# A change to a kernel

A Trainium2 kernel in raw Bass. Each change is traced through the code before it is run; then its result is given, and at the end why.

## The inputs

From the reference program:

~~~python
D_MODEL = 1024
BATCH = 1
SEQ = 256
DEPTH = 1
N_MEM = 256
HEAD_DIM = 64
FOX_HEADS = D_MODEL // HEAD_DIM
FOX_W = FOX_HEADS * HEAD_DIM
SB_HEADS = D_MODEL // HEAD_DIM
SB_W = SB_HEADS * HEAD_DIM
LRU_W = D_MODEL
LRU_BLOCKS = D_MODEL // HEAD_DIM
LRU_BW = LRU_W // LRU_BLOCKS
LRU_CONV = 4
LRU_C = 8.0
MEM_HEADS = 4
MEM_HD = D_MODEL // MEM_HEADS
MEM_W = MEM_HEADS * MEM_HD
N_BRANCH = 4
BRANCH_W = D_MODEL
D_FF = ((8 * D_MODEL // 3 + 255) // 256) * 256
FFN_CONV = 3
Q_BLOCK = 128
EPS = 1e-6
N_IN = 3 * FOX_W + FOX_HEADS + 2 * LRU_W + 3 * SB_W + MEM_W + N_BRANCH * D_MODEL
DEPTH_2 = 2
GRID_W = 64
CTX_LEN = 256
BRANCH_W_2 = 512
NA_HEADS = 8
NA_DH = BRANCH_W_2 // NA_HEADS
NA_WIN_R = 8
NA_WIN_C = 16
DA_HEADS = 4
DA_DH = 64
DA_VD = 2 * DA_DH
DA_QK = DA_HEADS * 2 * DA_DH
GM_GROUPS = 4
GM_CHUNK = 128
GM_GW = BRANCH_W_2 // GM_GROUPS
N_BRANCH_2 = 3
N_EXPERTS = 16
EC_CAPACITY = 2
EXPERT_FF = 1024
ROPE_THETA = 10000.0
ROPE_AXIS = DA_DH // 2
N_MOD = 6
def setup_inputs(seed=0):
    out = dict(first_inputs(seed))
    for name, value in second_inputs(seed + 1).items():
        if name != "x":
            out[name + "_2"] = value
    return out
def setup_inputs(seed=0):
    import zlib
    import numpy as np
    out = dict(_drawn_inputs(seed))
    spreads = {}
    factors = {'attn_norm_g': 5.416,
     'mem_norm_g': 8.0,
     'fox_q_norm_g': 8.0,
     'fox_k_norm_g': 8.0,
     'lru_conv_b': 4.619,
     'lru_b_a': 21.411,
     'lru_b_x': 8.0,
     'mem_q_norm_g': 8.0,
     'mem_k_norm_g': 8.0,
     'b_gate': 8.0,
     'ffn_norm_g': 4.198,
     'ffn_conv_b': 8.0,
     'g_norm1_2': 3.32,
     'g_norm2_2': 4.277,
     'na_rpb_2': 25.742,
     'da_lam_q1_2': 7.172,
     'da_lam_k1_2': 8.0,
     'da_lam_q2_2': 5.335,
     'da_lam_k2_2': 43.196,
     'da_subln_g_2': 25.078,
     'gm_ln_g_2': 5.86,
     'gm_ln_b_2': 8.0,
     'gm_b_s_2': 3.535}
    for name, (base, spread) in spreads.items():
        noise = np.random.default_rng([zlib.crc32(name.encode()), seed]).standard_normal(out[name].shape)
        drawn = base * np.exp(spread * noise) if base else spread * noise
        out[name] = jnp.asarray(drawn.astype(out[name].dtype))
    for name, factor in factors.items():
        out[name] = (out[name] * factor).astype(out[name].dtype)
    return out
~~~

## The kernel

This version passes the check below. Parts that the changes do not touch are left out, as marked.

~~~python
from contextlib import ExitStack, contextmanager
import numpy as np
import concourse.bass as bass
from concourse import mybir
F32 = mybir.dt.float32
F32R = mybir.dt.float32r
ACT = mybir.ActivationFunctionType
ALU = mybir.AluOpType
AX = mybir.AxisListType
P = 128
D = 1024
DC = D // P
T = 256
TT = T // P
HD = 64
HEADS = D // HD
FF = 2816
FC = FF // P
LAYERS = 2
BW = 512
BC = BW // P
NA_HEADS = BW // HD
EXPERTS = 16
CAP = 2 * T // EXPERTS
MODC = 6 * DC
GRID = 64
# ... lines 27 to 35 stand in the diff
WK_WORDS = 20736
CONSTS = {}
_at = 0
for _name, _n in (("ident", P), ("tri", P), ("ones", P), ("swap", P), ("causal", 2 * T),
                  ("sb_add", 2 * T), ("sb_neg", 2 * T), ("cos", T), ("sin", T), ("before", 2 * T),
                  ("slots", CAP), ("head_sum", DC * 16), ("row_sum", 4 * 16)):
    CONSTS[_name] = (_at, _at + _n)
    _at += _n
N_CONST = _at
PAR1 = {}
_at = 0
for _name, _n in (("attn_g", DC), ("mem_g", DC), ("ffn_g", DC), ("fox_q_g", 1), ("fox_k_g", 1),
                  ("mem_q_g", 2), ("mem_k_g", 2), ("conv_w", 4 * DC), ("conv_b", DC), ("b_a", DC),
                  ("b_x", DC), ("lam", DC), ("b_gate", 4 * DC), ("ffn_w", 3 * FC), ("ffn_b", FC),
                  ("b_forget", 1), ("w_forget", DC * 16)):
    PAR1[_name] = (_at, _at + _n)
    _at += _n
N_PAR1 = _at
PAR2 = {}
_at = 0
for _name, _n in (("b_ada", MODC), ("g1", DC), ("g2", DC), ("subln", 1), ("b_s", 4), ("lam_q", 2),
                  ("lam_k", 2), ("w_router", DC * 16), ("g_final", DC), ("c", DC * 2)):
    PAR2[_name] = (_at, _at + _n)
    _at += _n
N_PAR2 = _at
N_PAR = max(N_PAR1, N_PAR2)
TILE = DC * 512
STREAM_WORDS = (6 + 4 + 6 + 6 + 16 + 2 + FC // 2) * TILE + FC * D \
    + LAYERS * ((12 + 8) * TILE + 3 * 2 * (TILE + BC * 512) + (2 + 6 * EXPERTS) * TILE)
N_SLOTS = STREAM_WORDS // WORDS + 2
assert STREAM_WORDS % WORDS == 0
ADA_PIECES = 12 * TILE // PIECE
EXPERT_PIECES = 6 * TILE // PIECE
PIECES = STREAM_WORDS // PIECE
LAYER_PIECES = (PIECES - ((6 + 4 + 6 + 6 + 16 + 2 + FC // 2) * TILE + FC * D) // PIECE) // LAYERS
RAW = np.zeros(PIECES + 64, bool)
for _l in range(LAYERS):
    _lo = PIECES - (LAYERS - _l) * LAYER_PIECES
    RAW[_lo:_lo + ADA_PIECES] = True
    RAW[_lo + LAYER_PIECES - EXPERTS * EXPERT_PIECES:_lo + LAYER_PIECES] = True
RAW_BEFORE = np.concatenate([[0], np.cumsum(RAW)])
assert ADA_PIECES % 8 == 0 and EXPERT_PIECES % 8 == 0
class Cursor:
    def __init__(self, who):
        self.who = who
        self.p = 0
        self.s = 0
        self.g = 0
        self.i = None
        self.pieces_per = 0
        self.banks_per = 0
        self.rounds = {}
        self.stage = 0
    def base(self, kind):
        return self.rounds.get(kind, 0)
    def add(self, kind, n):
        self.rounds[kind] = self.base(kind) + n
    def piece_use(self, piece, k=0, unit=1, period=4):
        v = unit * (piece // period + k)
        return v if self.i is None else v + self.i * (unit * (self.pieces_per // period))
    def split_use(self, piece, k=0):
        v = (piece - int(RAW_BEFORE[piece])) // 4 + k
        return v if self.i is None else v + self.i * (self.pieces_per // 4)
    def bank(self):
        return self.g % NB
    def bank_use(self, k=0):
        v = self.g // NB + k
        return v if self.i is None else v + self.i * self.banks_per
def one(i):
    return slice(i, i + 1) if isinstance(i, int) else bass.ds(i, 1)
def span(i, n):
    return slice(i * n, i * n + n) if isinstance(i, int) else bass.ds(i * n, n)
def build(nc, a, out):
    ctx = ExitStack()
    with ctx:
        sb = lambda name, shape: ctx.enter_context(nc.sbuf_tensor(name, shape, F32))
        sem = lambda name: ctx.enter_context(nc.semaphore(name))
        with ExitStack() as place:
            ring = place.enter_context(nc.sbuf_tensor("ring", [P, R, WORDS], F32))
            WK = place.enter_context(nc.sbuf_tensor("WK", [P, WK_WORDS], F32))
        ring_lo = ctx.enter_context(nc.sbuf_tensor("ring_lo", [P, R, WORDS], F32R))
        WKR = ctx.enter_context(nc.sbuf_tensor("WKR", [P, WK_WORDS], F32R))
        piece_hi = ctx.enter_context(nc.sbuf_tensor("piece_hi", [P, 4, PIECE], F32R))
        A = ctx.enter_context(nc.sbuf_tensor("A", [P, 2, DC, 2 * T], F32R))
        AH, AL = A[:, 0], A[:, 1]
        XT = sb("XT", [P, DC, 2 * T])
        const = sb("const", [P, N_CONST])
        sel = sb("sel", [16, 16, P])
        head_sel = sb("head_sel", [16, DC, P])
        par = sb("par", [P, N_PAR])
        MOD = sb("MOD", [P, MODC, 2])
        gmod = sb("gmod", [P, DC, 2])
        small = sb("small", [P, 64])
        rowst = sb("rowst", [16, 2 * T])
        ps = ctx.enter_context(nc.psum_tensor("ps", [P, 8, 512], F32))
        def cst(name):
            lo, hi = CONSTS[name]
            return const[:, lo:hi]
        def p1(name, c=0, n=1):
            lo = PAR1[name][0] + c
            return par[:, lo:lo + n]
        def p2(name, c=0, n=1):
            lo = PAR2[name][0] + c
            return par[:, lo:lo + n]
        ident = cst("ident")
        ones = cst("ones")
        def wk(at, *shape):
            n = int(np.prod(shape))
            v = WK[:, at:at + n]
            if len(shape) == 1:
                return v
            names = "abcd"[:len(shape)]
            return v.rearrange(f"p ({' '.join(names)}) -> p {' '.join(names)}",
                               **{x: s for x, s in zip(names[1:], shape[1:])})
        def f32(x):
            return x.bitcast(F32)
        landed = [sem(f"landed{s}") for s in range(R)]
        hi_done = [sem(f"hi_done{j}") for j in range(4)]
        lo_done = [sem(f"lo_done{j}") for j in range(4)]
        piece_used = [sem(f"piece_used{j}") for j in range(4)]
        bank_full = [sem(f"bank_full{b}") for b in range(NB)]
        bank_free = [sem(f"bank_free{b}") for b in range(NB)]
        stage_done = sem("stage_done")
        loads = sem("loads")
        first_loads = sem("first_loads")
        const_load = sem("const_load")
        stored = sem("stored")
        act_step = sem("act_step")
        dve_step = sem("dve_step")
        pool_step = sem("pool_step")
        att_scores = sem("att_scores")
        att_nmax = sem("att_nmax")
        att_read = sem("att_read")
        att_exp = sem("att_exp")
        att_probs = sem("att_probs")
        att_turned = sem("att_turned")
        att_copied = sem("att_copied")
        att_y = sem("att_y")
        att_saved = sem("att_saved")
        sb_y = sem("sb_y")
        sb_saved = sem("sb_saved")
        sb_z = sem("sb_z")
        sb_abs = sem("sb_abs")
        sb_ln = sem("sb_ln")
        sb_l = sem("sb_l")
        sb_incl = sem("sb_incl")
        sb_logw = sem("sb_logw")
        sb_w = sem("sb_w")
        norm_sq = sem("norm_sq")
        norm_sd = sem("norm_sd")
        norm_r = sem("norm_r")
        x_hi = sem("x_hi")
        x_lo = sem("x_lo")
        y_hi = sem("y_hi")
        y_lo = sem("y_lo")
        moe_h = sem("moe_h")
        moe_g = sem("moe_g")
        moe_silu = sem("moe_silu")
        moe_hid = sem("moe_hid")
        moe_turned = sem("moe_turned")
        moe_copied = sem("moe_copied")
        moe_y = sem("moe_y")
        moe_saved = [sem(f"moe_saved{h}") for h in range(2)]
        lam_prod = sem("lam_prod")
        lru_xc = sem("lru_xc")
        lru_ri = sem("lru_ri")
        lru_gates = sem("lru_gates")
        lru_a = sem("lru_a")
        lru_om = sem("lru_om")
        lru_root = sem("lru_root")
        fox_z = sem("fox_z")
        fox_e = sem("fox_e")
        fox_cum = sem("fox_cum")
        rope_r = sem("rope_r")
        raw_gates = sem("raw_gates")
        silu_c = sem("silu_c")
        split_c = sem("split_c")
        normed = sem("normed")
        ln_var = sem("ln_var")
        ln_sd = sem("ln_sd")
        ln_done = sem("ln_done")
        aff_logits = sem("aff_logits")
        aff_exp = sem("aff_exp")
        affinities = sem("affinities")
        h2_hi = sem("h2_hi")
        h2_lo = sem("h2_lo")
        onehot = sem("onehot")
        no_context = sem("no_context")
        conv_done = sem("conv_done")
        silu_done = sem("silu_done")
        gate_used = sem("gate_used")
        looped = [att_scores, att_nmax, att_read, att_exp, att_probs, att_turned, att_copied,
                  att_y, att_saved, sb_y, sb_saved, sb_z, sb_abs, sb_ln, sb_l,
                  sb_incl, sb_logw, sb_w]
        class Steps:
            def __init__(self, eng, sem):
                self.eng, self.sem, self.n, self.i, self.per = eng, sem, 0, None, 0
            def __call__(self, ins):
                ins.then_inc(self.sem, 1)
                self.n += 1
# ... lines 236 to 242 stand in the diff
                if steps:
                    steps.i, steps.per, s0 = i, steps_per, steps.n
                yield i
            assert cur.p - p0 == pieces and cur.g - g0 == banks, (cur.p - p0, cur.g - g0)
            if steps:
                assert steps.n - s0 == steps_per, steps.n - s0
                steps.n += steps_per * (n - 1)
                steps.i = None
            cur.p += pieces * (n - 1)
            cur.s = cur.p + ahead
            cur.g += banks * (n - 1)
            cur.i = None
        def barrier(eng, cur):
            eng.drain().then_inc(stage_done, 1)
# ... lines 257 to 270 stand in the diff
            cur.s += 1
        def next_piece(eng, cur, n=1):
            for _ in range(n):
                cur.p += 1
                if RAW[cur.s]:
                    cur.s += 1
                    continue
                if cur.who == "act":
                    split_hi(eng, cur)
# ... lines 280 to 288 stand in the diff
            ins.then_inc(piece_used[(cur.p - 1) % 4], 1)
        def past_raw(eng, cur, n):
            cur.p += n
            while cur.s < cur.p + AHEAD:
                if RAW[cur.s]:
                    cur.s += 1
                elif cur.who == "act":
                    split_hi(eng, cur)
# ... lines 297 to 303 stand in the diff
        def three(out_, l, r, first, last):
            nc.tensor.matmul(out_, l[0], r[0], start=first, stop=False)
            nc.tensor.matmul(out_, l[0], r[1], start=False, stop=False)
            return nc.tensor.matmul(out_, l[1], r[0], start=False, stop=last)
        def bank_parts(pe, cur, parts, turn=False):
            b = cur.bank()
            if cur.g >= NB:
                pe.wait_ge(bank_free[b], cur.bank_use())
            for rows, at, n, pairs in parts:
                for k, (l, r) in enumerate(pairs):
                    if turn:
                        last = nc.tensor.transpose(ps[0:rows, b, at:at + n], l, r)
                    else:
                        last = nc.tensor.matmul(ps[0:rows, b, at:at + n], l, r,
                                                start=(k == 0), stop=(k == len(pairs) - 1))
            last.then_inc(bank_full[b], 1)
            cur.g += 1
        def read_bank(eng, cur, mine, op, piece=False):
            b = cur.bank()
            if mine:
                eng.wait_ge(bank_full[b], cur.bank_use(1))
                if piece:
                    eng.sem_inc(piece_used[cur.p % 4], 1)
                op(ps[:, b, :]).then_inc(bank_free[b], 1)
            cur.g += 1
            if piece:
                next_piece(eng, cur)
        def skip_fm(eng, cur, banks, kc=DC):
            for j in range(banks):
                read_bank(eng, cur, False, None, piece=(kc == DC or j % 2 == 1))
        def fm_banks(pe, cur, moving, n, banks, kc=DC, ready=None):
            for c in range(banks):
                b = cur.bank()
                if cur.g >= NB:
                    pe.wait_ge(bank_free[b], cur.bank_use())
                for k in range(kc):
                    block = c * kc + k
                    if block % 8 == 0:
                        hi, lo = piece_of(pe, cur)
                    if ready and c == 0:
                        ready(k)
                    at = slice(block % 8 * P, (block % 8 + 1) * P)
                    last = three(ps[:, b, 0:n], (hi[:, at], lo[:, at]), moving(k), k == 0, k == kc - 1)
                    if block % 8 == 7 and k < kc - 1:
                        last.then_inc(piece_used[(cur.p - 1) % 4], 1)
                last.then_inc(bank_full[b], 1)
                cur.g += 1
        def in_a(c0=0):
            return lambda n: lambda k: (AH[:, k, c0:c0 + n], AL[:, k, c0:c0 + n])
        def tm_tile(pe, cur, t0, tt):
            banks = [(cur.g + m) % NB for m in range(tt)]
            for j in range(4):
                hi, lo = piece_of(pe, cur)
                for m in range(tt):
                    if j == 0 and cur.g + m >= NB:
                        pe.wait_ge(bank_free[banks[m]], (cur.g + m) // NB)
                    tok = slice(t0 + m * P, t0 + (m + 1) * P)
                    for q in range(2):
                        k, w = 2 * j + q, slice(q * 512, q * 512 + 512)
                        last = three(ps[:, banks[m], :], (AH[:, k, tok], AL[:, k, tok]), (hi[:, w], lo[:, w]),
                                     k == 0, k == DC - 1)
                    if j == 3:
                        last.then_inc(bank_full[banks[m]], 1)
                if j < 3:
                    last.then_inc(piece_used[(cur.p - 1) % 4], 1)
            cur.g += tt
        def copies(eng, who, cur, dst, banks, n, scale=1.0, func=None, tm=False):
            if tm:
                next_piece(eng, cur, 3)
            for j in range(banks):
                def op(bank, j=j):
                    if who == "act":
                        return nc.scalar.activation(dst(j), bank[:, 0:n], func or ACT.Copy, scale=scale)
                    return nc.vector.tensor_scalar(dst(j), bank[:, 0:n], scale, None, ALU.mult)
                mine = who == "act" if func or j % 2 == 0 else who == "dve"
                read_bank(eng, cur, mine, op, piece=not tm or j == banks - 1)
        def split_x_act(act, cur, groups):
            for src_, hi in groups:
# ... lines 382 to 416 left out
        def att_pe(pe, cur, at):
            nk, n = at["nk"], at["n"]
            kc = nk // P
# ... lines 420 to 434 left out
            def turn(r):
                t = t_of(r, nk)
                pe.wait_ge(att_probs, CREDIT + base + r + 1)
                for j, heads in enumerate(chunks):
                    pe.wait_ge(att_copied, CREDIT + cbase + r * len(chunks) + j)
                    col = 0
                    for a in heads:
                        for k in range(kc):
# ... lines 443 to 468 left out
        def att_act(act, cur, steps, at):
            nk, n = at["nk"], at["n"]
            kc = nk // P
# ... lines 472 to 485 left out
            def copy(r):
                for j, heads in enumerate(chunks):
                    act.wait_ge(att_turned, CREDIT + cbase + r * len(chunks) + j + 1)
                    act.wait_ge(att_y, CREDIT + base + r)
                    words = len(heads) * kc * T
                    if words == 1024 and kc == 4:
# ... lines 492 to 553 left out
        def pair_att(n, nk, q, q0, k, k0, v, v0, y, y0, bias=None, diff=False):
            kc = nk // P
# ... lines 556 to 558 left out
            def pv(r):
                if diff:
                    return [(0, slice(0, P), 0, [(v[:, v0 + k_, r * P:(r + 1) * P], pt_all[:, 0, k_, :])
                                                 for k_ in range(kc)])]
                return [(a, slice(64 * a, 64 * a + 64), 0,
                         [(v[:, v0 + k_, r * P + 64 * a:r * P + 64 * a + 64], pt_all[:, a, k_, :])
                          for k_ in range(kc)]) for a in range(2)]
# ... lines 566 to 591 left out
        def main_norm_pe(pe, cur, n, split=True):
            b = cur.bank()
            if cur.g >= NB:
# ... lines 595 to 602 left out
        def main_norm_act(act, cur, steps, n, shift=None, split=True):
# ... lines 604 to 607 left out
            act.wait_ge(bank_free[g % NB], g // NB + 1)
# ... lines 609 to 624 left out
        def main_norm_dve(dve, cur, steps, n, gain, shift=None, split=True):
# ... lines 626 to 662 left out
        def head_norm_pe(pe, cur, h, between=lambda: None):
# ... lines 664 to 678 left out
        def head_norm_act(act, cur, steps, h, after_squares=lambda: None, between=lambda: None):
# ... lines 680 to 688 left out
        def qk_written(eng, cur, behind=0):
            for g in (cur.g - behind - 2, cur.g - behind - 1):
                eng.wait_ge(bank_free[g % NB], g // NB + 1)
        def head_norm_dve(dve, cur, steps, h, between=lambda: None):
# ... lines 693 to 716 left out
        def qk_pe(pe, cur, kq=0, kk=0, ready=None):
            fm_banks(pe, cur, in_a(kq)(T), T, DC, ready=ready)
            fm_banks(pe, cur, in_a(kk)(T), T, DC)
        def v_pe(pe, cur, kv=0):
            for _ in range(2):
                tm_tile(pe, cur, kv, TT)
        def qk_read(eng, who, cur, q_scale=1.0):
# ... lines 724 to 737 left out
        def forget_dve(dve, cur, steps):
# ... lines 739 to 741 left out
            dve.wait_ge(bank_free[(cur.g - 1) % NB], (cur.g - 1) // NB + 1)
# ... lines 743 to 834 left out
            flat = lambda x: x.rearrange("p a k t -> p (a k t)")
            for r in range(-1, SB_ROUNDS):
                if r + 1 < SB_ROUNDS:
                    L, z = SB_L[(r + 1) % 2], z_ps[(r + 1) % 2]
                    dve.wait_ge(sb_y, CREDIT + r - 2)
                    dve.wait_ge(sb_abs, CREDIT + r + 2)
                    steps(nc.vector.tensor_tensor(SB_Z[(r + 1) % 4], z, add, ALU.add))
                if r >= 0:
                    Z = SB_Z[r % 4]
                    dve.wait_ge(sb_incl, CREDIT + r + 1)
                    nc.vector.tensor_tensor(Z, Z, incl_ps, ALU.add).then_inc(sb_logw, 1)
                if r + 1 < SB_ROUNDS:
                    dve.wait_ge(sb_ln, CREDIT + r + 2)
                    dve.wait_ge(sb_incl, CREDIT + r)
                    steps(nc.vector.scalar_tensor_tensor(flat(L), flat(z), 0.0, flat(SB_LN[(r + 1) % 2]), ALU.max,
                                                         ALU.add))
                    nc.vector.tensor_tensor(L, L, neg, ALU.mult).then_inc(sb_l, 1)
        LX, LG, LXC, LR, LI, LA = (wk(2048 * j, DC, T) for j in range(6))
        LW = wk(18688, 2, DC, P)
        LY = YT[:, 1]
        sp8 = small[:, 16:24]
        def lru_pe(pe, cur):
            pe.wait_ge(loads, 16 * LOADS["lru_w"])
            for c in range(DC):
                pe.wait_ge(lru_xc, c + 1)
                bank_parts(pe, cur, [(P, g * T, T, [(LW[:, g, c, :], LXC[:, c, :])]) for g in range(2)])
        def lru_start_act(act, cur, steps):
            tmp = small[:, 24:32]
            steps(nc.scalar.activation(tmp, p1("lam", 0, DC), ACT.Abs))
            steps(nc.scalar.activation(tmp, tmp, ACT.Exp, scale=-1.0))
            nc.scalar.activation(tmp, tmp, ACT.Ln, bias=1.0).then_inc(lru_ri, 1)
        def lru_act(act, cur, steps):
            for c in range(DC):
                def op(bank, c=c):
                    nc.scalar.activation(LR[:, c, :], bank[:, 0:T], ACT.Sigmoid, bias=p1("b_a", c))
                    return nc.scalar.activation(LI[:, c, :], bank[:, T:2 * T], ACT.Sigmoid, bias=p1("b_x", c))
                read_bank(act, cur, True, op)
            act.drain().then_inc(lru_gates, 1)
            act.wait_ge(lru_om, 1)
            nc.scalar.activation(LA[:, :, :], LR[:, :, :], ACT.Exp).then_inc(lru_a, 1)
            steps(nc.scalar.activation(LR[:, :, :], LR[:, :, :], ACT.Tanh, scale=-1.0))
            act.drain().then_inc(lru_a, 1)
            act.wait_ge(lru_om, 2)
            nc.scalar.activation(LR[:, :, :], LR[:, :, :], ACT.Sqrt).then_inc(lru_root, 1)
        def lru_start_dve(dve, cur, steps):
            nlm = small[:, 32:40]
            steps(nc.vector.tensor_scalar(nlm, p1("lam", 0, DC), -1.0, 0.0, ALU.mult, ALU.max))
            dve.wait_ge(lru_ri, 1)
            steps(nc.vector.tensor_tensor(sp8, nlm, small[:, 24:32], ALU.add))
            steps(nc.vector.tensor_scalar(sp8, sp8, -LRU_C, None, ALU.mult))
        def lru_conv_dve(dve, cur, steps, g, c):
            dve.wait_ge(bank_free[g % NB], g // NB + 1)
            steps(nc.vector.tensor_scalar(LXC[:, c, :], LX[:, c, :], p1("conv_w", 3 * DC + c),
                                          p1("conv_b", c), ALU.mult, ALU.add))
            for j in range(1, 4):
                ins = nc.vector.scalar_tensor_tensor(
                    LXC[:, c, j:T], LX[:, c, 0:T - j], p1("conv_w", (3 - j) * DC + c), LXC[:, c, j:T],
                    ALU.mult, ALU.add)
                if j < 3:
                    steps(ins)
            ins.then_inc(lru_xc, 1)
        def lru_dve(dve, cur, steps):
            skip_banks(cur, DC)
            dve.wait_ge(lru_gates, 1)
            for c in range(DC):
                ins = nc.vector.tensor_scalar(LR[:, c, :], LR[:, c, :], sp8[:, c:c + 1], None, ALU.mult)
            ins.then_inc(lru_om, 1)
            dve.wait_ge(lru_xc, DC)
            steps(nc.vector.tensor_tensor(LI[:, :, :], LI[:, :, :], LXC[:, :, :], ALU.mult))
            dve.wait_ge(lru_a, 2)
            steps(nc.vector.tensor_tensor(LXC[:, :, :], LA[:, :, :], LA[:, :, :], ALU.mult))
            flat = lambda x: x.rearrange("p a t -> p (a t)")
            nc.vector.scalar_tensor_tensor(flat(LR), flat(LXC), 1.0, flat(LR), ALU.add, ALU.mult)\
                .then_inc(lru_om, 1)
            dve.wait_ge(lru_root, 1)
            steps(nc.vector.tensor_tensor(LI[:, :, :], LI[:, :, :], LR[:, :, :], ALU.mult))
            for c in range(DC):
                ins = nc.vector.tensor_tensor_scan(LXC[:, c, :], LA[:, c, :], LI[:, c, :], 0.0, ALU.mult, ALU.add)
# ... lines 913 to 919 stand in the diff
                for i in range(branches):
                    one_branch(i)
        def y_split(kc, n):
            v = WKR[:, 6400:6400 + 4096].rearrange("p (s k t) -> p s k t", s=2, k=kc)
            return v[:, 0, :, 0:n], v[:, 1, :, 0:n]
        def merge_pe(pe, cur, branches, kc, n):
            yh, yl = y_split(kc, n)
            def one_branch(i):
                for h in range(2):
                    fm_banks(pe, cur, in_a()(n), n, 4)
                    if h == 0:
                        pe.wait_ge(y_lo, cur.base("y") + 1 + i)
                    fm_banks(pe, cur, lambda k: (yh[:, k, :], yl[:, k, :]), n, 4, kc)
            merge_loop(pe, cur, branches, kc, one_branch)
            cur.add("y", branches)
        def merge_act(act, cur, branches, kc, n, y, bias):
            yh, _ = y_split(kc, n)
            def one_branch(i):
                for h in range(2):
                    act.wait_ge(gate_used, cur.base("merge") + 1 + h + i * 2)
                    if h == 0:
                        nc.scalar.activation(yh, y[:, one(i), :, 0:n].squeeze(1), ACT.Copy).then_inc(y_hi, 1)
                    for j in range(4):
                        def op(bank, j=j):
                            b = {} if bias is None else {"bias": bias(i, 4 * h + j)}
                            return nc.scalar.activation(GATE[:, j, 0:n], bank[:, 0:n], ACT.Sigmoid, **b)
                        read_bank(act, cur, True, op, piece=True)
                    skip_fm(act, cur, 4, kc)
            merge_loop(act, cur, branches, kc, one_branch)
            cur.add("merge", 2 * branches + 1)
        def merge_dve(dve, cur, steps, branches, kc, n, y):
            yh, yl = y_split(kc, n)
            steps(nc.vector.memset(MIXT[:, :, 0:n], 0.0))
            dve.drain().then_inc(gate_used, 1)
            cur.add("merge", 1)
            def one_branch(i):
                dve.wait_ge(y_hi, cur.base("y") + 1 + i)
                nc.vector.tensor_tensor(yl, y[:, one(i), :, 0:n].squeeze(1), f32(yh), ALU.subtract).then_inc(y_lo, 1)
                for h in range(2):
                    skip_fm(dve, cur, 4)
                    dve.wait_ge(bank_free[(cur.g - 1) % NB], cur.bank_use(0 if cur.g % NB == 0 else 1))
                    for j in range(4):
                        def op(bank, j=j):
                            steps(nc.vector.tensor_tensor(GATE[:, j, 0:n], GATE[:, j, 0:n], bank[:, 0:n], ALU.mult))
                            m = MIXT[:, 4 * h + j, 0:n]
                            return nc.vector.tensor_tensor(m, m, GATE[:, j, 0:n], ALU.add)
                        read_bank(dve, cur, True, op, piece=(kc == DC or j % 2 == 1))
                    dve.drain().then_inc(gate_used, 1)
            merge_loop(dve, cur, branches, kc, one_branch, steps=steps, per=8)
            cur.add("merge", 2 * branches)
            cur.add("y", branches)
        def out_pe(pe, cur, n):
            def ready(k):
                if k % 4 == 0:
                    pe.wait_ge(x_lo, cur.base("x") + k // 4 + 1)
            fm_banks(pe, cur, in_a()(n), n, DC, ready=ready)
            cur.add("x", 2)
        def out_act(act, cur, n):
            split_x_act(act, cur, [(MIXT[:, c:c + 4, 0:n], AH[:, c:c + 4, 0:n]) for c in (0, 4)])
            skip_fm(act, cur, DC)
        def out_dve(dve, cur, n, gain=None):
            split_x_dve(dve, cur, [(MIXT[:, c:c + 4, 0:n], AH[:, c:c + 4, 0:n], AL[:, c:c + 4, 0:n]) for c in (0, 4)])
            for h in range(2):
                for j in range(4):
                    c = 4 * h + j
                    def op(bank, c=c):
                        if gain is None:
                            return nc.vector.tensor_tensor(XT[:, c, 0:n], XT[:, c, 0:n], bank[:, 0:n], ALU.add)
                        for st in range(n // T):
                            tok = slice(st * T, (st + 1) * T)
                            ins = nc.vector.scalar_tensor_tensor(XT[:, c, tok], bank[:, tok], gain(c, st),
                                                                 XT[:, c, tok], ALU.mult, ALU.add)
                        return ins
                    read_bank(dve, cur, True, op, piece=True)
        FG_RAW = wk(0, 2, T)
        FH = wk(512, FC, T)
        UPS = FC // 2
# ... lines 997 to 1000 left out
        def up_loop(eng, cur, tile_, steps=None, per=0):
            with loop(eng, cur, 2, pieces=16, banks=16, steps=steps, steps_per=4 * per) as i:
# ... lines 1003 to 1015 left out
        def up_dve(dve, cur, steps):
# ... lines 1017 to 1019 left out
            def tile_(n):
# ... lines 1021 to 1025 left out
                for j in range(2):
# ... lines 1027 to 1037 left out
                    dve.wait_ge(bank_full[g % NB], cur.bank_use(1 + g // NB - cur.g // NB))
                    dve.sem_inc(piece_used[cur.p % 4], 1)
# ... lines 1040 to 1074 left out
        def ada_pe(pe, cur):
            pe.wait_ge(split_c, cur.base("ada") + 1)
            filled = []
            def product(g):
                b = cur.bank()
                if cur.g >= NB:
# ... lines 1081 to 1113 left out
        def ada_dve(dve, cur, steps, layer):
            nc.vector.memset(CS[:, :, :], 0.0).then_inc(silu_c, 1)
            dve.wait_ge(loads, 16 * LOADS["par"][layer])
            pieces = ADA_PIECES // 3
            def rows(g):
                cur.p += pieces
                dve.wait_ge(bank_full[cur.bank()], cur.bank_use(1))
                dve.sem_inc(piece_used[(cur.p - 1) % 4], 1)
# ... lines 1122 to 1141 left out
        def proj2_pe(pe, cur, nq, ready=None, between=lambda: None):
# ... lines 1143 to 1146 left out
        def proj2_read(eng, who, cur, nq, between=lambda: None):
# ... lines 1148 to 1159 left out
        def rope_pe(pe, cur):
            assert NB == 2 * BC
# ... lines 1162 to 1185 left out
        def lam_dve(dve, cur, steps, lam_init, g):
            dve.wait_ge(bank_free[g % NB], g // NB + 1)
# ... lines 1188 to 1218 left out
        def gmlp_mix_pe(pe, cur, tt, layer):
# ... lines 1220 to 1223 left out
            for m in range(tt):
                g = cur.g - tt
                pe.wait_ge(bank_free[g % NB], g // NB + 1)
# ... lines 1227 to 1254 left out
        def route_pe(pe, cur, st):
# ... lines 1256 to 1266 left out
            pe.wait_ge(bank_free[g % NB], g // NB + 1)
# ... lines 1268 to 1282 left out
        def route_act(act, cur, steps, st):
# ... lines 1284 to 1292 left out
            for m in range(tt):
                if m == 0:
                    act.wait_ge(bank_free[(cur.g - 1) % NB], (cur.g - 1) // NB + 1)
# ... lines 1296 to 1315 left out
        def route_dve(dve, cur, steps, st):
# ... lines 1317 to 1321 left out
            dve.wait_ge(bank_full[g % NB], g // NB + 1)
            lg = ps[:, g % NB, 0:16 * tt].rearrange("p (m e) -> p m e", m=tt)
# ... lines 1324 to 1333 left out
            for e in range(EXPERTS):
                if e >= 2:
                    dve.wait_ge(bank_free[(cur.g - 2) % NB], (cur.g - 2) // NB + 1)
# ... lines 1337 to 1349 left out
            dve.wait_ge(bank_free[(cur.g - 1) % NB], (cur.g - 1) // NB + 1)
# ... lines 1351 to 1362 left out
            for b in range(NB):
                last = cur.g - 1 - (cur.g - 1 - b) % NB
                dve.wait_ge(bank_full[b], last // NB + 1)
# ... lines 1366 to 1418 left out
        def experts_act(act, cur, st):
# ... lines 1420 to 1424 left out
                ins.then_inc(moe_saved[1], 1)
            for e in range(EXPERTS):
                n = e0 + e
                act.wait_ge(moe_h, n + 1)
                act.sem_inc(piece_used[(p0 + 24 * e + 7) % 4], 1)
                if n >= 1:
                    act.wait_ge(moe_hid, n)
                nc.scalar.activation(SG, ps[:, 2 * (e % 2), :], ACT.Silu).then_inc(moe_silu, 1)
                if e > 0:
                    save(e - 1)
                act.wait_ge(moe_turned, n + 1)
                if n >= 1:
                    act.wait_ge(moe_y, n)
                nc.scalar.activation(HIDT, ps[:, 4 + e % 2, :].rearrange("p (c s) -> p c s", c=4), ACT.Copy).then_inc(moe_copied, 1)
            save(EXPERTS - 1)
            past_raw(act, cur, EXPERTS * EXPERT_PIECES)
            cur.add("moe", EXPERTS)
        def experts_dve(dve, cur, st):
            e0, p0 = cur.base("moe"), cur.p
            def save(e):
                dve.wait_ge(moe_y, e0 + e + 1)
                dve.sem_inc(piece_used[(p0 + 24 * e + 23) % 4], 1)
                for s in range(st):
                    ins = save_expert(e, s, 0, nc.vector.tensor_copy)
                ins.then_inc(moe_saved[0], 1)
            for e in range(EXPERTS):
                n = e0 + e
                if e > 0:
                    save(e - 1)
                dve.wait_ge(moe_g, n + 1)
                dve.sem_inc(piece_used[(p0 + 24 * e + 15) % 4], 1)
                dve.wait_ge(moe_silu, n + 1)
                if n >= 2:
                    dve.wait_ge(moe_turned, n - 1)
                nc.vector.tensor_tensor(HID[:, e % 2, :], SG, ps[:, 2 * (e % 2) + 1, :], ALU.mult).then_inc(moe_hid, 1)
            save(EXPERTS - 1)
            past_raw(dve, cur, EXPERTS * EXPERT_PIECES)
            cur.add("moe", EXPERTS)
        def scatter_pe(pe, cur, st):
            for c in range(DC):
                bank_parts(pe, cur, [(P, s * T, T, [(YE[:, s, g, c * P:(c + 1) * P], GT[:, s, g, :]) for g in range(4)])
                                     for s in range(st)])
        def scatter_dve(dve, cur, st):
            for c in range(DC):
                def op(bank, c=c):
                    for s in range(st):
                        tok = slice(s * T, (s + 1) * T)
                        ins = nc.vector.scalar_tensor_tensor(XT[:, c, tok], bank[:, tok], MOD[:, 5 * DC + c, s:s + 1],
                                                             XT[:, c, tok], ALU.mult, ALU.add)
                    return ins
                read_bank(dve, cur, True, op)
        OUT = wk(8192, TT, D)
        def turn_out_pe(pe, cur):
            for m in range(TT):
                for h in range(2):
                    bank_parts(pe, cur, [(P, c * P, P, [(HF[:, 4 * h + c, m * P:(m + 1) * P], ident)])
                                         for c in range(4)], turn=True)
        def turn_out_act(act, cur):
            for m in range(TT):
                for h in range(2):
                    read_bank(act, cur, True, lambda bank, m=m, h=h: nc.scalar.activation(
                        OUT[:, m, h * 512:(h + 1) * 512], bank, ACT.Copy))
        LOADS = {"start": 3, "cum_out": 4, "cum_in": 5, "lru_w": 6}
        LOADS["par"] = [8 + 5 * l for l in range(LAYERS)]
        LOADS["nab"] = [LOADS["par"][l] + 1 for l in range(LAYERS)]
        LOADS["ln"] = [LOADS["par"][l] + 4 for l in range(LAYERS)]
        block = ctx.enter_context(nc.Block())
        ended = []
        @block.sync
        def _(sp):
            def load(t, j):
                sp.dma_start(ring[:, j, :], a["stream"][one(t)].rearrange("a p w -> (a p) w")).then_inc(landed[j], 16)
            sp.dma_start(const[:, 0:P], a["const"][:, 0:P]).then_inc(first_loads, 16)
            sp.dma_start(XIN_TM[:, 0:2, :], a["x"].rearrange("a (m p) d -> p (a m) d", p=P)).then_inc(first_loads, 16)
            sp.dma_start(XIN_TM[:, 2:4, :], a["mem"].rearrange("a (m p) d -> p (a m) d", p=P)).then_inc(first_loads, 16)
            sp.dma_start(const[:, P:], a["const"][:, P:]).then_inc(const_load, 16)
            for j in range(R):
# ... lines 1502 to 1514 stand in the diff
            cur = Cursor("pe")
            pe.wait_ge(first_loads, 16 * 3)
            turn_in_pe(pe, cur, XIN_TM, range(4))
            barrier(pe, cur)
            main_norm_pe(pe, cur, 2 * T)
            qk_pe(pe, cur, ready=norm_ready(pe, cur, 2 * T))
            forget_pe(pe, cur)
            head_norm_pe(pe, cur, fox_norm, between=lambda: v_pe(pe, cur))
            barrier(pe, cur)
            att_pe(pe, cur, fox)
            barrier(pe, cur)
            fm_banks(pe, cur, in_a()(T), T, 2 * DC)
            lru_pe(pe, cur)
            barrier(pe, cur)
            qk_pe(pe, cur)
            v_pe(pe, cur)
            barrier(pe, cur)
            sb_pe(pe, cur)
            barrier(pe, cur)
            qk_pe(pe, cur, 0, T)
            head_norm_pe(pe, cur, mem_norm, between=lambda: v_pe(pe, cur, T))
            barrier(pe, cur)
            att_pe(pe, cur, mem_att)
            barrier(pe, cur)
            merge_pe(pe, cur, 4, DC, T)
            barrier(pe, cur)
            out_pe(pe, cur, T)
            barrier(pe, cur)
            main_norm_pe(pe, cur, T)
            norm_ready(pe, cur, T)(DC - 1)
            up_pe(pe, cur)
            barrier(pe, cur)
            down_pe(pe, cur)
            barrier(pe, cur)
            pe.wait_ge(loads, 16 * LOADS["par"][0])
            turn_in_pe(pe, cur, CTX_TM, range(2))
            for layer in range(LAYERS):
                n = T if layer == LAYERS - 1 else 2 * T
                ada_pe(pe, cur)
                barrier(pe, cur)
                main_norm_pe(pe, cur, 2 * T)
                proj2_pe(pe, cur, n, ready=norm_ready(pe, cur, 2 * T))
                barrier(pe, cur)
                att_pe(pe, cur, na_x)
                barrier(pe, cur)
                if n > T:
                    att_pe(pe, cur, na_ctx)
                    barrier(pe, cur)
                proj2_pe(pe, cur, n, between=lambda: (rope_pe(pe, cur), lam_pe(pe, cur)))
                barrier(pe, cur)
                att_pe(pe, cur, da_x)
                barrier(pe, cur)
                if n > T:
                    att_pe(pe, cur, da_ctx)
                    barrier(pe, cur)
                head_norm_pe(pe, cur, da_norm(n, 0.0), between=lambda: tm_tile(pe, cur, 0, n // P))
                tm_tile(pe, cur, 0, n // P)
                barrier(pe, cur)
                gmlp_mix_pe(pe, cur, n // P, layer)
                barrier(pe, cur)
                merge_pe(pe, cur, 3, BC, n)
                barrier(pe, cur)
                out_pe(pe, cur, n)
                barrier(pe, cur)
                main_norm_pe(pe, cur, n, split=False)
                barrier(pe, cur)
                route_pe(pe, cur, n // T)
                barrier(pe, cur)
                experts_pe(pe, cur, n // T)
                barrier(pe, cur)
                scatter_pe(pe, cur, n // T)
                barrier(pe, cur)
            main_norm_pe(pe, cur, T, split=False)
            barrier(pe, cur)
            turn_out_pe(pe, cur)
            barrier(pe, cur)
            ended.append((cur.stage, cur.p, cur.g))
        @block.scalar
        def _(act):
# ... lines 1594 to 1603 left out
            act.wait_ge(bank_full[(cur.g - 1) % NB], (cur.g - 1) // NB + 1)
# ... lines 1605 to 1682 left out
        def _(dve):
# ... lines 1684 to 1778 left out
            assert len(set(ended)) == 1, ended
        @block.gpsimd
        def _(pool):
# ... lines 1782 to 1810 left out
            for layer in range(LAYERS):
                n = T if layer == LAYERS - 1 else 2 * T
                assert n_loads == LOADS["par"][layer], (n_loads, layer)
# ... lines 1814 to 1845 left out
            assert cur.stage == ended[0][0], (cur.stage, ended)
# ... lines 1847 to 1850 left out
def _stream(x):
# ... lines 1852 to 1886 left out
        for at, f in ((4, fm), (0, fm), (1, tm), (5, fm), (2, fm), (3, tm), (6, tm), (7, tm)):
# ... lines 1888 to 1897 left out
    assert sum(w.shape[1] for w in parts) == STREAM_WORDS, (sum(w.shape[1] for w in parts), STREAM_WORDS)
    stream = np.zeros((N_SLOTS, P, WORDS), np.float32)
    at = 0
    for w in parts:
        while w.shape[1]:
            n = min(WORDS - at % WORDS, w.shape[1])
            stream[at // WORDS, :, at % WORDS:at % WORDS + n] = w[:, :n]
# ... lines 1905 to 2005 left out
~~~

## The check

Each version is built for the chip and then run in the instruction-level simulator with its race detector on. The run must end, and the outputs must be finite and agree with the reference within bounds. A version can fail by a data race, a semaphore race, a deadlock, NaN or inf, wrong values, a read of memory that it has not written, or a refusal by the build. The simulator fills memory that was never written with NaN and refuses most reads of bytes that still belong to an earlier tile.

## Change 1, to the kernel above

~~~diff
--- before.py
+++ after.py
@@ -27,9 +27,10 @@
 EPS = 1e-6
 NEG = -1e30
 LRU_C = 8.0
-R = 4
+R = 8
 PIECE = 1024
-WORDS = 2 * PIECE
+PER_SLOT = 1
+WORDS = PER_SLOT * PIECE
 AHEAD = 3
 NB = 8
 CREDIT = 4
@@ -236,7 +237,7 @@
                 self.eng.wait_ge(self.sem, self.n if self.i is None else self.n + self.i * self.per)
         @contextmanager
         def loop(eng, cur, n, pieces=0, banks=0, steps=None, steps_per=0):
-            assert pieces % (2 * R) == 0 and banks % NB == 0
+            assert pieces % (PER_SLOT * R) == 0 and banks % NB == 0
             p0, g0, ahead = cur.p, cur.g, cur.s - cur.p
             with eng.Fori(0, n) as i:
                 cur.i, cur.pieces_per, cur.banks_per = i, pieces, banks // NB
@@ -257,14 +258,14 @@
             cur.stage += 1
             eng.wait_ge(stage_done, 4 * cur.stage)
         def split_hi(act, cur):
-            j, slot, at = cur.s % 4, cur.s // 2 % R, cur.s % 2 * PIECE
-            act.wait_ge(landed[slot], cur.piece_use(cur.s, 1, 16, 2 * R))
+            j, slot, at = cur.s % 4, cur.s // PER_SLOT % R, cur.s % PER_SLOT * PIECE
+            act.wait_ge(landed[slot], cur.piece_use(cur.s, 1, 16, PER_SLOT * R))
             if cur.s >= 4:
                 act.wait_ge(piece_used[j], cur.piece_use(cur.s))
             nc.scalar.activation(piece_hi[:, j, :], ring[:, slot, at:at + PIECE], ACT.Copy).then_inc(hi_done[j], 1)
             cur.s += 1
         def split_lo(dve, cur):
-            j, slot, at = cur.s % 4, cur.s // 2 % R, cur.s % 2 * PIECE
+            j, slot, at = cur.s % 4, cur.s // PER_SLOT % R, cur.s % PER_SLOT * PIECE
             dve.wait_ge(hi_done[j], cur.split_use(cur.s, 1))
             nc.vector.tensor_tensor(ring_lo[:, slot, at:at + PIECE], ring[:, slot, at:at + PIECE],
                                     f32(piece_hi[:, j, :]), ALU.subtract).then_inc(lo_done[j], 1)
@@ -280,9 +281,9 @@
                 if cur.who == "dve":
                     split_lo(eng, cur)
         def raw_piece(pe, cur):
-            slot, at = cur.p // 2 % R, cur.p % 2 * PIECE
+            slot, at = cur.p // PER_SLOT % R, cur.p % PER_SLOT * PIECE
             assert RAW[cur.p]
-            pe.wait_ge(landed[slot], 16 * (cur.p // (2 * R) + 1))
+            pe.wait_ge(landed[slot], 16 * (cur.p // (PER_SLOT * R) + 1))
             cur.p += 1
             return ring[:, slot, at:at + PIECE]
         def raw_used(ins, cur):
@@ -297,7 +298,7 @@
                 else:
                     split_lo(eng, cur)
         def piece_of(pe, cur):
-            j, slot, at = cur.p % 4, cur.p // 2 % R, cur.p % 2 * PIECE
+            j, slot, at = cur.p % 4, cur.p // PER_SLOT % R, cur.p % PER_SLOT * PIECE
             pe.wait_ge(lo_done[j], cur.split_use(cur.p, 1))
             cur.p += 1
             return piece_hi[:, j, :], ring_lo[:, slot, at:at + PIECE]
@@ -913,7 +914,7 @@
             steps(ins)
             steps(nc.vector.tensor_tensor(LY, LXC[:, :, :], LG[:, :, :], ALU.mult))
         def merge_loop(eng, cur, branches, kc, one_branch, steps=None, per=0):
-            if 2 * (4 + kc // 2) % (2 * R) == 0:
+            if 2 * (4 + kc // 2) % (PER_SLOT * R) == 0:
                 with loop(eng, cur, branches, pieces=2 * (4 + kc // 2), banks=16, steps=steps, steps_per=per) as i:
                     one_branch(i)
             else:
@@ -1502,13 +1503,13 @@
                 load(j, j)
             with sp.Fori(0, N_SLOTS // R - 1) as i:
                 for j in range(R):
-                    q = 2 * j + 1
-                    sp.wait_ge(piece_used[q % 4], i * 2 + (q // 4 + 1))
+                    q = PER_SLOT * j + PER_SLOT - 1
+                    sp.wait_ge(piece_used[q % 4], i * (PER_SLOT * R // 4) + (q // 4 + 1))
                     load(i * R + (R + j), j)
             turns = N_SLOTS // R - 1
             for j in range(N_SLOTS % R):
-                q = 2 * j + 1
-                sp.wait_ge(piece_used[q % 4], turns * 2 + q // 4 + 1)
+                q = PER_SLOT * j + PER_SLOT - 1
+                sp.wait_ge(piece_used[q % 4], turns * (PER_SLOT * R // 4) + q // 4 + 1)
                 load(R * (turns + 1) + j, j)
         @block.tensor
         def _(pe):
~~~

### Trace

**Step 1. The diff, hunk by hunk.**
- Constants: `R` 4 → 8, new `PER_SLOT = 1`, `WORDS` 2048 → 1024. Touches the shapes of `ring` and `ring_lo`, the list `landed`, `N_SLOTS` and the DRAM `stream`.
- `loop`: the assert's period `2 * R` becomes `PER_SLOT * R`.
- `split_hi`: slot, offset and the period of the wait on `landed[slot]`.
- `split_lo`: slot and offset into `ring` and `ring_lo`.
- `raw_piece`: slot, offset and the wait value on `landed[slot]`.
- `piece_of`: slot and offset into `ring_lo`.
- `merge_loop`: the period in the test that picks the hardware loop.
- The `sp` block: index and value of the `piece_used` wait before each refill, in the loop and in the tail.

**Step 2. Space, semaphores, periods.** `ring` was [128, 4, 2048] fp32 and is now [128, 8, 1024]: 8192 words, 32 KiB per partition in both. `ring_lo` has the same shape, so its placement over `ring` and that of `WKR` over `WK` keep their offsets. `landed` grows from 4 to 8. The printed declarations give 8 + 12 + 16 + 2 in lists and 68 single semaphores, near 106; the Trainium skill, "Trainium Kernel Development and Optimization", gives the 256 on the core, of which some are reserved. `PER_SLOT * R` is 8, as `2 * R` was, so the `loop` assert and `merge_loop` decide as before: `kc = 8` gives 16 % 8 = 0 (hardware loop), `kc = 4` gives 12 % 8 = 4 (unrolled).

**Step 3. Do pieces move?** The old address of piece p in a partition was `(p // 2 % 4) * 2048 + (p % 2) * 1024`, which equals `(p % 8) * 1024`. The new one is `(p % 8) * 1024 + 0`. Piece 5: 4096 + 1024 = 5120 before, 5120 after. Every reader, writer and `bass` slice hits the same bytes; only the DMA size changes, to [128, 1024] fp32, 4 KiB per partition, cut from `stream` of shape `(N_SLOTS, P, WORDS)`.

**Step 4. Slot counts.** `TILE` = 4096 = 4 pieces. The first part is 51 tiles = 204 pieces plus `FC * D` = 22 pieces: 226. A layer is 80 + 3·2·(4 + 2) + 98·4 = 80 + 36 + 392 = 508 pieces. `PIECES` = 226 + 1016 = 1242. `N_SLOTS` was 623 and is now 1244; `turns` = 155 − 1 = 154, tail 1244 % 8 = 4. The loop loads t = 8 … 8·153 + 15 = 1239, the tail 1240 … 1243, the last index of `stream`. Before, the tail loaded slots 620 … 622, that is pieces up to 1245.

**Step 5. Are look-ahead splits past the end still fed?** The padding shrinks from pieces 1242–1245 to 1242–1243. `past_raw` runs `while cur.s < cur.p + AHEAD`. `RAW` is true for the last `EXPERTS * EXPERT_PIECES` = 384 pieces, 858 … 1241. After the last experts stage `cur.p` = 1242, so the loop passes the raw pieces and then reaches 1242, 1243 and 1244. `RAW` has `PIECES + 64` entries, zero from 1242 on, so all three go to `split_hi` on ScalarE.

**Step 6. The three waits.** `act.wait_ge(landed[slot], cur.piece_use(cur.s, 1, 16, PER_SLOT * R))` gives 16·(s // 8 + 1) outside a loop.
- s = 1242: slot 2, value 16·156. Loads into slot 2 are t = 2, 10, …, 1242: 156 loads. Met.
- s = 1243: slot 3, value 16·156, loads t = 3 … 1243: 156. Met.
- s = 1244: slot 4, 1244 // 8 = 155, value 16·156 = 2496. Loads into slot 4: the prologue `load(4, 4)` and 154 loop trips, t = 4 … 1236. The tail runs `range(N_SLOTS % R)` = j 0 … 3 and skips slot 4. That is 155 loads, and `landed[4]` ends at 2480.

Cross-check on the passing version: piece 1244 had slot 622 % 4 = 2 and value 16·156; slot 2 received t = 2 … 622, 156 loads, since the tail covered j 0 … 2. The `+ 2` in `N_SLOTS` meant four padding pieces, enough for three look-ahead splits; it now means two. The only increment of `landed` in the printed code is in `load`. ScalarE therefore waits for 2496 on a semaphore that stops at 2480.

**Step 7. Does the cursor arithmetic hold?** Is `cur.p` truly 1242 at the last `past_raw`? `experts_act` ends with `past_raw(act, cur, EXPERTS * EXPERT_PIECES)`, and `RAW` places the experts at the end of each layer, `_lo + LAYER_PIECES` = `PIECES` for the last one. `raw_piece` asserts `RAW[cur.p]` on TensorE and `ended` compares `cur.p` across engines. `cur.s` at entry is below 1245, so the loop runs through 1244. `experts_dve` likewise calls `split_lo` for 1244 and waits on `hi_done[0]`, which that `split_hi` never increments. Both engines miss `barrier`, so `stage_done` stays short and TensorE stops before `scatter_pe`.

**Step 8. Is there an earlier fault in the refill waits?** Now q = j, and the load of piece 8(i+1) + j waits `piece_used[j % 4] >= 2i + j // 4 + 1`, the count that includes piece 8i + j, the slot's previous tenant. Trip 0: j = 0 waits `piece_used[0] >= 1`, j = 5 waits `piece_used[1] >= 2`. Trip 153, j = 7: `piece_used[3] >= 308`, piece 1231. Even indices are new for `sp`. `split_hi` waits `piece_used[j] >= s // 4` for every j, which needs one increment per piece on each index over split pieces. Over an expert's raw pieces the printed increments sit on pieces 7, 15, 23; with p0 = 350 or 858 these have index 1, and TensorE's `raw_used` covers the piece it is called after. The bodies of `ada_pe` and `experts_pe` are left out. Their totals must be full on all four indices, because the splits after a raw run (pieces 734–736 are raw, 782 onward split) wait on `s // 4`. Each slot has one DMA in flight per semaphore, so `landed` counts stay unambiguous.

**Step 9. Refill timing in the middle.** Piece p + 8 is loaded once piece p is released, earlier than before for even p, and the splitter asks only three pieces ahead. `piece_used` for a split piece comes after `bank_full` or from the last matmul, which follows `lo_done`, so all readers of the slot are done. No cycle or overwrite arises in the printed lines.

**Step 10. Weighing.** Space, addresses and periods are unchanged, and the refill waits close on the printed lines, with the raw-piece releases unseen; an early release there could give a race before the end, which is only possible. The shortfall of step 6 is certain on every schedule: `landed[4]` stops at 2480 against 2496. The run should stall near the end of the last layer, with ScalarE in `split_hi` for piece 1244 and the other engines behind it.

Verdict before the run: it deadlocks (chance of passing: 4 in 100).

### Result

The version deadlocked.

~~~text
DeadlockException: Deadlock detected!
simulate(): machine quiescent with 6 timeline(s) still parked — deadlock:
  The program has branches, so an instruction said to be still to come may never run.
  Core 0: ACT is stuck at I-15763 (EventSemaphore, just before kernel.py:265): landed4 (Sem104) is 2480 and must be >= 2496. Everything found on this core that adds to it has run; SP I-116 (DMACopy, kernel.py:1497) is the last in program order.
  Core 0: SP is stuck at I-19761 (EventSemaphore, just after kernel.py:1497): barrier_Pool_Activation_PE_DVE_SP_release (Sem97) is 0 and must be >= 1. PL I-19764 (EventSemaphore) would add 4, but comes 6 instructions after I-19743, where PL is stuck.
  Core 0: DVE is stuck at I-19562 (TensorTensor, kernel.py:270): hi_done0 (Sem108) is 95 and must be >= 96. ACT I-15764 (Activation, kernel.py:265) would add 1, but comes 1 instruction after I-15763, where ACT is stuck.
  Core 0: PL is stuck at I-19743 (Drain, just after kernel.py:1315): stage_done (Sem136) is 154 and must be >= 156. ACT I-15765 (Drain, just before kernel.py:607) would add 1, but comes 2 instructions after I-15763, where ACT is stuck; 13 more instructions would add to it.
  Core 0: PE is stuck at I-12872 (EventSemaphore, just before kernel.py:318): stage_done (Sem136) is 154 and must be >= 156. PL I-19743 (Drain, just after kernel.py:1315) would add 1, but PL is stuck at it; 13 more instructions would add to it.
~~~

## Trying a fix

Step 6 of the trace found this fault. ACT at kernel.py:265 needs `landed4` at 2496 for piece 1244 but holds 2480; `hi_done0` and `stage_done` are its followers. A repair must pad `N_SLOTS` by `AHEAD` pieces, rounded up to slots; `sp` and `_stream` both follow it.

~~~diff
--- before.py
+++ after.py
@@ -64,5 +64,5 @@
 STREAM_WORDS = (6 + 4 + 6 + 6 + 16 + 2 + FC // 2) * TILE + FC * D \
     + LAYERS * ((12 + 8) * TILE + 3 * 2 * (TILE + BC * 512) + (2 + 6 * EXPERTS) * TILE)
-N_SLOTS = STREAM_WORDS // WORDS + 2
+N_SLOTS = STREAM_WORDS // WORDS + (AHEAD + PER_SLOT - 1) // PER_SLOT
 assert STREAM_WORDS % WORDS == 0
 ADA_PIECES = 12 * TILE // PIECE
~~~

`N_SLOTS` becomes 1245, `turns` stays 154 and the tail runs j 0 to 4. The added load of 1244 waits `piece_used[0] >= 310`, the release of piece 1236, and brings `landed[4]` to 2496. On-chip space is unchanged, and the DRAM stream gains one zero slot. The failed run reached the last stages, so only a late fault, or a fixed stream size in a left-out line, remains a small risk. Chance of passing: 93 in 100.

The patched version passed the check.

The run confirms that a load behind piece 1244 lets the program end with outputs in bounds, in the simulator only, since the patched version was not run on a chip. The patch cures the fault and keeps all eight one-piece slots; it gives up one more DRAM slot of zeros, loaded and split but read by no matmul. The try's "must pad" was too strict, for `past_raw` is another place: it could pass over indices from `PIECES` on without a split.

## Why change 1 failed

The rule comes from the code: each look-ahead split needs a load behind it, so with `past_raw` and `RAW` as they stand the padding beyond `PIECES` has to cover `AHEAD` pieces. Before the change, `+ 2` slots of two pieces each covered the three splits with one to spare. A chip would hang too (not run): no load adds the missing 16, and the Trainium skill, "Debugging Trainium Hangs", names an unsatisfiable semaphore wait as a cause of hangs.

The trace in hindsight. Step 6 decided it, and step 7 named the wait at which VectorE parked. Step 8 rested on the left-out bodies of `ada_pe` and `experts_pe`; the patched version ran to its end without a race report, which settles that doubt for the simulator only.

To carry over. When the unit of a streamed ring changes size, recount constants stated in that unit, such as padding in slots, against the consumer's look-ahead in pieces. Compare the last wait value on each slot's semaphore with the number of loads that slot receives, the tail included.
